# Startup layer norm with parameters broadcast on the tensor engine, and a block-diagonal form of the triangular solve in the RWKV branch

A Trainium2 kernel in Tile, reviewed for correctness before it was run.

## The reference

~~~python
import math
import jax, jax.numpy as jnp
from jax import lax
import numpy as np
D_MODEL = 1024
BATCH = 1
SEQ = 512
DEPTH = 2
BRANCH_WIDTH = D_MODEL // 2
N_BRANCH = 3
POOL_WINDOWS = (2, 4, 8, 16)
POOL_GROUPS = len(POOL_WINDOWS)
POOL_WIDTH = BRANCH_WIDTH
POOL_GROUP_DIM = POOL_WIDTH // POOL_GROUPS
DA_HEAD_DIM = 64
DA_WIDTH = BRANCH_WIDTH
DA_HEADS = DA_WIDTH // (2 * DA_HEAD_DIM)
Q_BLOCK = 128
REL_BUCKETS = 32
REL_MAX_DIST = 128
RW_WIDTH = BRANCH_WIDTH
RW_HEAD_DIM = 64
RW_HEADS = RW_WIDTH // RW_HEAD_DIM
DECAY_RANK = 64
ICLR_RANK = 64
GATE_RANK = 128
RW_LOW = 2 * DECAY_RANK + 2 * ICLR_RANK + GATE_RANK
RW_SHIFT_WIDTH = 3 * RW_WIDTH + RW_LOW
RW_SPLITS = [RW_WIDTH, 2 * RW_WIDTH, 3 * RW_WIDTH,
             3 * RW_WIDTH + 2 * DECAY_RANK, 3 * RW_WIDTH + 2 * DECAY_RANK + 2 * ICLR_RANK]
GN_EPS = 64e-5
IN_SPLITS = [POOL_WIDTH, POOL_WIDTH + DA_WIDTH, POOL_WIDTH + 2 * DA_WIDTH,
             POOL_WIDTH + 3 * DA_WIDTH, POOL_WIDTH + 3 * DA_WIDTH + RW_SHIFT_WIDTH]
D_IN = POOL_WIDTH + 3 * DA_WIDTH + RW_SHIFT_WIDTH + N_BRANCH * D_MODEL
D_FF = 4 * D_MODEL
LN_EPS = 1e-5
kernel_name = 'hybrid_pool_diffattn_rwkv7_encoder'
def layer_norm(x, g, b):
    xf = x.astype(jnp.float32)
    mu = jnp.mean(xf, axis=-1, keepdims=True)
    var = jnp.mean(jnp.square(xf - mu), axis=-1, keepdims=True)
    return ((xf - mu) * lax.rsqrt(var + LN_EPS) * g + b).astype(x.dtype)
def multiscale_pool(u, pool_w, pool_scale):
    b, s, _ = u.shape
    uf = u.astype(jnp.float32)
    csum = jnp.concatenate([jnp.zeros((b, 1, POOL_WIDTH), jnp.float32), jnp.cumsum(uf, axis=1)], axis=1)
    t = jnp.arange(s)
    means = []
    for gi, win in enumerate(POOL_WINDOWS):
        left = win // 2
        right = win - 1 - left
        hi = jnp.minimum(t + right + 1, s)
        lo = jnp.maximum(t - left, 0)
        cg = csum[..., gi * POOL_GROUP_DIM:(gi + 1) * POOL_GROUP_DIM]
        cnt = (hi - lo).astype(jnp.float32)[None, :, None]
        means.append((cg[:, hi] - cg[:, lo]) / cnt)
    pooled = jnp.stack(means, axis=2)
    mixed = (pooled - uf.reshape(b, s, POOL_GROUPS, POOL_GROUP_DIM)).astype(u.dtype)
    y = jnp.einsum('bsgc,gcd->bsgd', mixed, pool_w).reshape(b, s, POOL_WIDTH)
    return y * pool_scale
def rel_bucket(rel):
    half = REL_BUCKETS // 2
    max_exact = half // 2
    n = jnp.abs(rel)
    nf = jnp.maximum(n, 1).astype(jnp.float32)
    large = max_exact + (jnp.log(nf / max_exact) / math.log(REL_MAX_DIST / max_exact)
                         * (half - max_exact)).astype(jnp.int32)
    large = jnp.minimum(large, half - 1)
    return jnp.where(rel > 0, half, 0) + jnp.where(n < max_exact, n, large)
def diff_attention(q, k, v, lam_vecs, subln_g, rel_table, layer_idx):
    b, s, _ = q.shape
    dtype = q.dtype
    q = q.reshape(b, s, DA_HEADS, 2, DA_HEAD_DIM) * (DA_HEAD_DIM ** -0.5)
    k = k.reshape(b, s, DA_HEADS, 2, DA_HEAD_DIM)
    v = v.reshape(b, s, DA_HEADS, 2 * DA_HEAD_DIM)
    lam_init = 0.8 - 0.6 * math.exp(-0.3 * layer_idx)
    lf = lam_vecs.astype(jnp.float32)
    lam = jnp.exp(jnp.sum(lf[0] * lf[1])) - jnp.exp(jnp.sum(lf[2] * lf[3])) + lam_init
    n_blk = s // Q_BLOCK
    qb = q.reshape(b, n_blk, Q_BLOCK, DA_HEADS, 2, DA_HEAD_DIM).transpose(1, 0, 2, 3, 4, 5)
    k_pos = jnp.arange(s)
    def block(args):
        q_blk, start = args
        logits = jnp.einsum('bqhmd,bkhmd->bhmqk', q_blk, k).astype(jnp.float32)
        rel = k_pos[None, :] - (start + jnp.arange(Q_BLOCK))[:, None]
        bias = rel_table[rel_bucket(rel)].astype(jnp.float32)
        logits = logits + bias.transpose(2, 0, 1)[None, :, None]
        p = jax.nn.softmax(logits, axis=-1)
        attn = p[:, :, 0] - lam * p[:, :, 1]
        return jnp.einsum('bhqk,bkhd->bqhd', attn.astype(v.dtype), v)
    starts = jnp.arange(n_blk) * Q_BLOCK
    o = lax.map(block, (qb, starts))
    o = o.transpose(1, 0, 2, 3, 4).reshape(b, s, DA_HEADS, 2 * DA_HEAD_DIM).astype(jnp.float32)
    o = o * lax.rsqrt(jnp.mean(o * o, axis=-1, keepdims=True) + 1e-5) * subln_g
    o = o * (1.0 - lam_init)
    return o.reshape(b, s, DA_WIDTH).astype(dtype)
def centred_token_shift(z, mu_prev, mu_next):
    prev = jnp.pad(z, ((0, 0), (1, 0), (0, 0)))[:, :-1]
    nxt = jnp.pad(z, ((0, 0), (0, 1), (0, 0)))[:, 1:]
    return z + mu_prev * (prev - z) + mu_next * (nxt - z)
def wkv7_scan(r, w, k, v, kk, a, reverse):
    b, s, h, n = r.shape
    def step(state, inp):
        r_t, w_t, k_t, v_t, kk_t, a_t = inp
        sa = jnp.einsum('bhij,bhj->bhi', state, -kk_t)
        state = (state * w_t[:, :, None, :] + sa[..., None] * (kk_t * a_t)[:, :, None, :]
                 + v_t[..., None] * k_t[:, :, None, :])
        return state, jnp.einsum('bhij,bhj->bhi', state, r_t)
    xs = tuple(jnp.moveaxis(t, 1, 0) for t in (r, w, k, v, kk, a))
    _, y = lax.scan(step, jnp.zeros((b, h, n, n), jnp.float32), xs, reverse=reverse)
    return jnp.moveaxis(y, 0, 1)
def rwkv7_bidir(z, mu_prev, mu_next, w0, w2, a0, a2, g2, k_k, k_a, r_k, gn_g, gn_b):
    out_dtype = z.dtype
    b, s, _ = z.shape
    z = centred_token_shift(z.astype(jnp.float32), mu_prev, mu_next)
    r, k, v, lw, la, lg = jnp.split(z, RW_SPLITS, axis=-1)
    def heads(t):
        return t.reshape(t.shape[:-1] + (RW_HEADS, RW_HEAD_DIM))
    lw = lw.reshape(b, s, 2, DECAY_RANK)
    la = la.reshape(b, s, 2, ICLR_RANK)
    w_log = -jax.nn.softplus(-(w0 + jnp.einsum('bsdr,drc->bsdc', jnp.tanh(lw), w2))) - 0.5
    decay = heads(jnp.exp(-jnp.exp(w_log)))
    iclr = heads(jax.nn.sigmoid(a0 + jnp.einsum('bsdr,drc->bsdc', la, a2)))
    gate = jnp.matmul(jax.nn.sigmoid(lg), g2)
    rh, kh, vh = heads(r), heads(k), heads(v)
    kk = kh * heads(k_k)
    kk = kk / jnp.maximum(jnp.sqrt(jnp.sum(kk * kk, axis=-1, keepdims=True)), 1e-12)
    k_a_h = heads(k_a)
    def direction(d, reverse):
        a_d = iclr[:, :, d]
        k_d = kh * (1.0 + (a_d - 1.0) * k_a_h)
        return wkv7_scan(rh, decay[:, :, d], k_d, vh, kk, a_d, reverse)
    y = direction(0, False) + direction(1, True)
    mu = jnp.mean(y, axis=-1, keepdims=True)
    var = jnp.mean(jnp.square(y - mu), axis=-1, keepdims=True)
    y = ((y - mu) * lax.rsqrt(var + GN_EPS)).reshape(b, s, RW_WIDTH) * gn_g + gn_b
    bonus = jnp.sum(rh * kh * heads(r_k), axis=-1, keepdims=True) * vh
    out = (y + bonus.reshape(b, s, RW_WIDTH)) * gate
    return out.astype(out_dtype)
def hybrid_mixer(h, w_in, pool_w, pool_scale, da_lambda, da_subln_g, rel_bias,
                 rw_mu_prev, rw_mu_next, rw_w0, rw_w2, rw_a0, rw_a2, rw_g2, rw_k_k, rw_k_a, rw_r_k,
                 rw_gn_g, rw_gn_b, w_branch, b_gate, w_out, layer_idx):
    b, s, _ = h.shape
    p = jnp.einsum('bsd,de->bse', h, w_in)
    u, q, k, v, zr, gl = jnp.split(p, IN_SPLITS, axis=-1)
    y_a = multiscale_pool(u, pool_w, pool_scale)
    y_b = diff_attention(q, k, v, da_lambda, da_subln_g, rel_bias, layer_idx)
    y_c = rwkv7_bidir(zr, rw_mu_prev, rw_mu_next, rw_w0, rw_w2, rw_a0, rw_a2, rw_g2,
                      rw_k_k, rw_k_a, rw_r_k, rw_gn_g, rw_gn_b)
    ys = jnp.stack([y_a, y_b, y_c], axis=2)
    branch = jnp.einsum('bsnc,ncd->bsnd', ys, w_branch)
    gates = jax.nn.sigmoid(gl.reshape(b, s, N_BRANCH, D_MODEL) + b_gate)
    merged = jnp.sum(gates * branch, axis=2)
    return jnp.einsum('bsd,de->bse', merged, w_out)
def setup_inputs(seed: int = 0) -> dict:
    key = jax.random.key(seed)
    ks = iter(jax.random.split(key, 40))
    L = DEPTH
    W = BRANCH_WIDTH
    beta = (8.0 * DEPTH) ** -0.25
    def nrm(shape, scale):
        return scale * jax.random.normal(next(ks), shape, jnp.float32)
    def unif(shape, lo, hi):
        return jax.random.uniform(next(ks), shape, jnp.float32, lo, hi)
    return {
        'x': nrm((BATCH, SEQ, D_MODEL), 1.0),
        'ln0_g': 1.0 + nrm((D_MODEL,), 0.05),
        'ln0_b': nrm((D_MODEL,), 0.01),
        'w_in': nrm((L, D_MODEL, D_IN), D_MODEL ** -0.5),
        'pool_w': nrm((L, POOL_GROUPS, POOL_GROUP_DIM, POOL_GROUP_DIM), POOL_GROUP_DIM ** -0.5),
        'pool_scale': 1.0 + nrm((L, POOL_WIDTH), 0.05),
        'da_lambda': nrm((L, 4, DA_HEAD_DIM), 0.1),
        'da_subln_g': 1.0 + nrm((L, 2 * DA_HEAD_DIM), 0.05),
        'rel_bias': nrm((REL_BUCKETS, DA_HEADS), 0.5),
        'rw_mu_prev': unif((L, RW_SHIFT_WIDTH), 0.0, 0.5),
        'rw_mu_next': unif((L, RW_SHIFT_WIDTH), 0.0, 0.5),
        'rw_w0': unif((L, 2, RW_WIDTH), -5.0, 2.0),
        'rw_w2': nrm((L, 2, DECAY_RANK, RW_WIDTH), 0.5 * DECAY_RANK ** -0.5),
        'rw_a0': nrm((L, 2, RW_WIDTH), 0.1),
        'rw_a2': nrm((L, 2, ICLR_RANK, RW_WIDTH), ICLR_RANK ** -0.5),
        'rw_g2': nrm((L, GATE_RANK, RW_WIDTH), GATE_RANK ** -0.5),
        'rw_k_k': 0.85 + nrm((L, RW_WIDTH), 0.05),
        'rw_k_a': 1.0 + nrm((L, RW_WIDTH), 0.05),
        'rw_r_k': nrm((L, RW_WIDTH), 0.1),
        'rw_gn_g': 1.0 + nrm((L, RW_WIDTH), 0.05),
        'rw_gn_b': nrm((L, RW_WIDTH), 0.01),
        'w_branch': nrm((L, N_BRANCH, W, D_MODEL), beta * W ** -0.5),
        'b_gate': nrm((L, N_BRANCH, D_MODEL), 0.01),
        'w_out': nrm((L, D_MODEL, D_MODEL), beta * D_MODEL ** -0.5),
        'ln1_g': 1.0 + nrm((L, D_MODEL), 0.05),
        'ln1_b': nrm((L, D_MODEL), 0.01),
        'w_up': nrm((L, D_MODEL, D_FF), D_MODEL ** -0.5),
        'w_down': nrm((L, D_FF, D_MODEL), beta * D_FF ** -0.5),
        'ln2_g': 1.0 + nrm((L, D_MODEL), 0.05),
        'ln2_b': nrm((L, D_MODEL), 0.01),
    }
def reference(x, ln0_g, ln0_b, w_in, pool_w, pool_scale, da_lambda, da_subln_g, rel_bias,
              rw_mu_prev, rw_mu_next, rw_w0, rw_w2, rw_a0, rw_a2, rw_g2, rw_k_k, rw_k_a, rw_r_k,
              rw_gn_g, rw_gn_b, w_branch, b_gate, w_out, ln1_g, ln1_b, w_up, w_down, ln2_g, ln2_b):
    alpha = (2.0 * DEPTH) ** 0.25
    x = layer_norm(x, ln0_g, ln0_b)
    for l in range(DEPTH):
        mix = hybrid_mixer(x, w_in[l], pool_w[l], pool_scale[l], da_lambda[l], da_subln_g[l], rel_bias,
                           rw_mu_prev[l], rw_mu_next[l], rw_w0[l], rw_w2[l], rw_a0[l], rw_a2[l], rw_g2[l],
                           rw_k_k[l], rw_k_a[l], rw_r_k[l], rw_gn_g[l], rw_gn_b[l],
                           w_branch[l], b_gate[l], w_out[l], l)
        x = layer_norm(alpha * x + mix, ln1_g[l], ln1_b[l])
        hid = jnp.square(jax.nn.relu(jnp.einsum('bsd,df->bsf', x, w_up[l])))
        x = layer_norm(alpha * x + jnp.einsum('bsf,fd->bsd', hid, w_down[l]), ln2_g[l], ln2_b[l])
    return x
_drawn_inputs = setup_inputs
def setup_inputs(seed=0):
    import zlib
    import numpy as np
    out = dict(_drawn_inputs(seed))
    spreads = {}
    factors = {'ln0_b': 3.62,
     'pool_scale': 8.0,
     'da_lambda': 3.459,
     'da_subln_g': 8.0,
     'rw_w2': 8.0,
     'rw_a0': 8.0,
     'rw_a2': 2.898,
     'rw_k_k': 29.471,
     'rw_k_a': 8.0,
     'rw_r_k': 3.173,
     'rw_gn_g': 8.0,
     'rw_gn_b': 64.0,
     'b_gate': 8.0,
     'ln1_b': 3.668,
     'ln2_b': 3.774}
    for name, (base, spread) in spreads.items():
        noise = np.random.default_rng([zlib.crc32(name.encode()), seed]).standard_normal(out[name].shape)
        drawn = base * np.exp(spread * noise) if base else spread * noise
        out[name] = __import__('jax').numpy.asarray(drawn.astype(out[name].dtype))
    for name, factor in factors.items():
        out[name] = (out[name] * factor).astype(out[name].dtype)
    return out
~~~

## The kernel before

This version passed the check below.

Parts that the change does not touch are left out, as marked.

~~~python
import math
from contextlib import ExitStack
from itertools import chain, islice
import numpy as np
import concourse.bass as bass
import concourse.tile as tile
from concourse import mybir
F32 = mybir.dt.float32
F32R = mybir.dt.float32r
I32 = mybir.dt.int32
AF = mybir.ActivationFunctionType
ALU = mybir.AluOpType
AX = mybir.AxisListType
D = 1024
S = 512
DEPTH = 2
W = 512
NK = D // 128
NT = S // 128
DFF = 4096
NB = 3
HD = 64
C = 64
NC = S // C
SHIFT = 1920
GN_EPS = 64e-5
LN_EPS = 1e-5
ALPHA = (2.0 * DEPTH) ** 0.25
DECAY_C = math.exp(-0.5)
COL_U, COL_Q, COL_K, COL_V, COL_Z, COL_G = 0, 512, 1024, 1536, 2048, 3968
P_MP, P_MN, P_W0, P_A0, P_KK, P_KA, P_RK, P_GG, P_GB, P_PS, P_BG, P_SG = (
    0, 15, 30, 38, 46, 50, 54, 58, 62, 66, 70, 94)
N_PAR = 95
C_ID, C_CEN, C_MASK, C_BLK, C_ONE, C_EL, C_ER, C_I2 = 0, 128, 256, 384, 386, 388, 420, 452
N_CST = 516
N_SEL, S_BO = 640, 512
BANKS = {"d": 2, "l": 2, "t": 1, "c": 1, "a": 2}
ALL_BANKS = "dlatdlac"
FILL = (0.5, 25.0, 2.0, 1.55, 1.2, 6, 1.2)
# ... lines 40 to 80 left out
def weave(main, fill, ratio, start=0.0):
    m = f = 0.0
    for us in main:
        m += us
        while f < ratio * (m - start):
# ... lines 86 to 88 left out
            f += us
def alternate(one, other):
    for us in one:
        yield us
# ... lines 93 to 97 left out
class Enc:
# ... lines 99 to 101 left out
    def T(self, pool, shape, tag, bufs=None, dt=F32):
# ... lines 103 to 105 left out
        return pool.tile(shape, dt, name=f"{tag}_{self.n}", tag=tag, **kw)
    def acc(self, tag="d"):
        return self.T(self.ps, [128, 512], tag, BANKS[tag])
    def split(self, src, shape, pool, tag, bufs, eng=None):
        th, tl = (tag + "h", tag + "l") if isinstance(tag, str) else tag
        hi = self.T(pool, shape, th, bufs, F32R)
        lo = self.T(pool, shape, tl, bufs, F32R)
        self.nc.scalar.copy(hi, src)
        (eng or self.nc.vector).tensor_tensor(lo, src, hi, ALU.subtract)
        return hi, lo
    def wload(self, src, k, n):
        raw = self.T(self.P, [128, k, n], "wraw", 3)
        self.nc.sync.dma_start(raw, src.rearrange("(k p) c -> p k c", p=128))
        return raw
    def wsplit(self, raw, k, n, pool=None):
        return self.split(raw, [128, k, n], pool or self.P, "w", 2, self.lo_engine)
    def wtiles(self, src, ncols):
        for c0 in range(0, ncols, 128):
            raw = self.early.pop(0) if self.early else self.wload(src[:, c0:c0 + 128], NK, 128)
            yield self.wsplit(raw, NK, 128)
    def mm(self, *args, **kw):
        self.anchor = self.nc.tensor.matmul(*args, **kw).ins
    def block(self, calls, after):
        def dep(i, of, sync):
            kind = mybir.DependencyClass.Sync if sync else mybir.DependencyClass.NoSync
            self.tc.add_manual_dep(i, of.name, mybir.DependencyInfo(kind, mybir.DependencyReason.DATA), reason="block")
        for n, (args, kw) in enumerate(calls):
            i = self.nc.tensor.matmul(*args, **kw).ins
            if self.anchor is not None:
                dep(i, self.anchor, False)
            if n == 0:
                for of in after:
                    dep(i, of.ins, True)
            self.anchor = i
    def mm3(self, out, wh, wl, xh, xl, first, last):
        mm = self.nc.tensor.matmul
        mm(out, wh, xh, start=first, stop=False)
        mm(out, wh, xl, start=False, stop=False)
        mm(out, wl, xh, start=False, stop=last)
    def quarters(self, H, src):
        raw = self.wload(src, NK, 128).rearrange("p (b k) c -> p b (k c)", b=2)
        his, los = [], []
        for b in range(2):
            hi, lo = (self.T(H, [128, S], "hh", None, F32R) for _ in range(2))
            self.nc.scalar.copy(hi, raw[:, b])
            self.nc.gpsimd.tensor_tensor(lo, raw[:, b], hi, ALU.subtract)
            his.append(hi.rearrange("p (k c) -> p k c", k=4))
            los.append(lo.rearrange("p (k c) -> p k c", k=4))
        return his, los
    def dense_halves(self, wts, tags="dl"):
        wts = [next(wts) for _ in tags]
        pss = [self.acc(t) for t in tags]
        for h in range(2):
            t = slice(h * 256, h * 256 + 256)
            for ps, (wh, wl) in zip(pss, wts):
                for k in range(NK):
                    if isinstance(wh, list):
                        h, l = wh[k // 4][:, k % 4, :], wl[k // 4][:, k % 4, :]
                    else:
                        h, l = wh[:, k, :], wl[:, k, :]
                    self.mm3(ps[:, t], h, l, self.xh[:, k, t], self.xl[:, k, t], k == 0, k == NK - 1)
        return pss
    def dense(self, wt, tag="d"):
        ps = self.acc(tag)
        wh, wl = wt
        for k in range(NK):
            self.mm3(ps, wh[:, k, :], wl[:, k, :], self.xh[:, k, :], self.xl[:, k, :], k == 0, k == NK - 1)
        return ps
    def ln_params(self, L, g, b):
        gb = self.T(L, [128, 2, D], "lngb", 1)
        self.nc.sync.dma_start(gb[:, 0, :], g.partition_broadcast(128))
        self.nc.sync.dma_start(gb[:, 1, :], b.partition_broadcast(128))
        return gb
    def ln_tile(self, L, s, add, gb, it, eps, dst, transpose=True, banks="tc", bufs=2, pool=False):
        nc = self.nc
        V, A, G = nc.vector, nc.scalar, nc.gpsimd
        half = [slice(h * 512, h * 512 + 512) for h in range(2)]
        sm = self.T(L, [128, 2], "lnsm", bufs)
        y = self.T(L, [128, D], "lny", bufs)
        for h in range(2):
            if add is None:
                A.activation(y[:, half[h]], s[:, half[h]], AF.Identity, accum_out=sm[:, h:h + 1])
            else:
                V.tensor_tensor_reduce(s[:, half[h]], s[:, half[h]], add[h], op0=ALU.add, op1=ALU.add, scale=1.0,
                                       scalar=0.0, accum_out=sm[:, h:h + 1])
# ... lines 191 to 197 left out
        G.tensor_tensor(r, ve, self.mhalf, ALU.pow)
        for h in range(1 if pool else 2):
            V.scalar_tensor_tensor(y[:, half[h]], s[:, half[h]], nm, gb[:, 0, half[h]], ALU.add, ALU.mult)
        for h in range(2):
            if pool and h:
                G.tensor_scalar(s[:, half[h]], s[:, half[h]], nm, r, ALU.add, ALU.mult)
                G.tensor_tensor(s[:, half[h]], s[:, half[h]], gb[:, 0, half[h]], ALU.mult)
                G.tensor_tensor(s[:, half[h]], s[:, half[h]], gb[:, 1, half[h]], ALU.add)
            else:
                V.scalar_tensor_tensor(s[:, half[h]], y[:, half[h]], r, gb[:, 1, half[h]], ALU.mult, ALU.add)
            if dst is not None:
                nc.sync.dma_start(dst[it * 128:(it + 1) * 128, half[h]], s[:, half[h]])
            if transpose:
                ps = self.acc(banks[h])
                for k in range(4):
                    nc.tensor.transpose(ps[:, k * 128:(k + 1) * 128], s[:, (h * 4 + k) * 128:(h * 4 + k + 1) * 128],
                                        self.ident)
                pv = ps.rearrange("p (k t) -> p k t", k=4)
                xh = self.xh[:, h * 4:h * 4 + 4, it * 128:(it + 1) * 128]
                xl = self.xl[:, h * 4:h * 4 + 4, it * 128:(it + 1) * 128]
                A.copy(xh, pv)
                V.tensor_tensor(xl, pv, xh, ALU.subtract)
    def run(self):
        tc, nc, a = self.tc, self.nc, self.a
        V, A, G = nc.vector, nc.scalar, nc.gpsimd
        with ExitStack() as ctx:
            self.P = P = ctx.enter_context(tc.tile_pool(name="P", bufs=1))
            self.ps = ctx.enter_context(tc.tile_pool(name="ps", bufs=1, space=bass.MemoryType.PSUM))
            self.dr = ctx.enter_context(tc.tile_pool(name="dr", bufs=1, space=bass.MemoryType.DRAM))
            self.xh = self.T(P, [128, NK, S], "xh", dt=F32R)
            self.xl = self.T(P, [128, NK, S], "xl", dt=F32R)
            self.xs = self.T(self.dr, [S, D], "xs")
            self.sc = self.T(self.dr, [NC, 2, 128, 4, 5, C], "sc")
            self.bs = self.T(self.dr, [4, 1024], "bs")
            self.bvd = self.T(self.dr, [4, 128, S], "bvd")
            self.yad = self.T(self.dr, [4, 128, S], "yad")
            self.gd = self.T(self.dr, [2, NK, 128, S], "gd")
            self.lo_engine = G
            self.mhalf = self.T(P, [128, 1], "mhalf")
            G.memset(self.mhalf, -0.5)
            with tc.tile_pool(name="LW", bufs=1, side="right") as LW, tc.tile_pool(name="L0", bufs=1, side="right") as L:
                self.cst = cst = self.T(P, [128, N_CST], "cst")
                self.ident = cst[:, C_ID:C_ID + 128]
                ss, raws = [], []
                for it in range(NT):
                    ss.append(self.T(L, [128, D], "s", NT))
                    nc.sync.dma_start(ss[it], a["x"][0, it * 128:(it + 1) * 128, :])
                    if it == 0:
                        nc.scalar.dma_start(cst, a["cst"])
                    if it == 1:
                        gb = self.ln_params(L, a["ln0_g"], a["ln0_b"])
                    if it % 2:
                        raws += [self.wload(a["w_in"][0][:, COL_Z + i * 128:COL_Z + (i + 1) * 128], NK, 128)
                                 for i in ((12, 13), (14,))[it // 2]]
                for it in range(2):
                    self.ln_tile(L, ss[it], None, gb, it, LN_EPS, self.xs, banks=("tc", "ll")[it], bufs=NT, pool=it == 1)
                wts = [self.split(raws[i], [128, NK, 128], LW, "w", 3, G) for i in range(3)]
                for it in range(2, NT):
                    self.ln_tile(L, ss[it], None, gb, it, LN_EPS, self.xs, banks=("aa", "tc")[it - 2], bufs=NT)
                self.early = [self.wload(a["w_in"][0][:, COL_Z + i * 128:COL_Z + (i + 1) * 128], NK, 128) for i in (4, 0)]
                self.sel = self.T(P, [128, N_SEL], "sel", dt=F32R)
                sel = self.T(L, [128, N_SEL], "self")
                nc.sync.dma_start(sel, a["sel"])
                A.copy(self.sel, sel)
                self.par, self.lams = [], []
                self.params(0, self.T(L, [128, 128], "tmp", 1))
                self.lora_ps = self.dense_halves(iter(wts), "ddl")
            for l in range(DEPTH):
                self.layer(l)
    def params(self, l, tmp):
        nc, a, P = self.nc, self.a, self.P
        rows = tmp[:N_PAR, :128]
        for src, col, n in (
            (a["rw_mu_prev"][l], P_MP, 15), (a["rw_mu_next"][l], P_MN, 15),
            (a["rw_w0"][l].rearrange("d c -> (d c)"), P_W0, 8), (a["rw_a0"][l].rearrange("d c -> (d c)"), P_A0, 8),
            (a["rw_k_k"][l], P_KK, 4), (a["rw_k_a"][l], P_KA, 4), (a["rw_r_k"][l], P_RK, 4),
            (a["rw_gn_g"][l], P_GG, 4), (a["rw_gn_b"][l], P_GB, 4), (a["pool_scale"][l], P_PS, 4),
            (a["b_gate"][l].rearrange("n c -> (n c)"), P_BG, 24), (a["da_subln_g"][l], P_SG, 1),
        ):
            nc.sync.dma_start(rows[col:col + n, :], src.rearrange("(n c) -> n c", c=128))
        ps = self.acc("t")
        nc.tensor.transpose(ps[:, :N_PAR], rows, self.ident[:N_PAR, :N_PAR])
        par = self.T(P, [128, N_PAR + 19], f"par{l}")
        nc.vector.tensor_copy(par[:, :N_PAR], ps[:, :N_PAR])
        c0 = par[:, N_PAR:N_PAR + 15]
        nc.vector.tensor_tensor(c0, par[:, P_MP:P_MP + 15], par[:, P_MN:P_MN + 15], ALU.add)
        nc.vector.tensor_scalar(c0, c0, -1.0, 1.0, ALU.mult, ALU.add)
        for col, n in ((P_W0, 8), (P_A0, 8), (P_KA, 4), (P_BG, 24)):
            nc.vector.tensor_scalar(par[:, col:col + n], par[:, col:col + n], 0.5, None, ALU.mult)
        nc.vector.tensor_scalar(par[:, N_PAR + 15:N_PAR + 19], par[:, P_KA:P_KA + 4], -1.0, 1.0, ALU.mult, ALU.add)
        lam_init = 0.8 - 0.6 * math.exp(-0.3 * l)
        nc.vector.tensor_scalar(par[:, P_SG:P_SG + 1], par[:, P_SG:P_SG + 1], 1.0 - lam_init, None, ALU.mult)
        self.par.append(par)
    def lambdas(self, l, tmp):
        nc, a, P = self.nc, self.a, self.P
        lam_init = 0.8 - 0.6 * math.exp(-0.3 * l)
        lv = tmp[:, :256].rearrange("p (a b) -> p a b", a=4)
        nc.sync.dma_start(lv, a["da_lambda"][l].partition_broadcast(128))
        lp = tmp[:, 256:384].rearrange("p (a b) -> p a b", a=2)
        nc.vector.tensor_tensor(lp, lv[:, 0::2, :], lv[:, 1::2, :], ALU.mult)
        ls = tmp[:, 384:386]
        nc.vector.tensor_reduce(ls, lp, axis=AX.X, op=ALU.add)
        le = tmp[:, 386:388]
        nc.scalar.activation(le, ls, AF.Exp)
        lam = self.T(P, [128, 1], f"lam{l}")
        nc.vector.tensor_tensor(lam, le[:, 0:1], le[:, 1:2], ALU.subtract)
        nc.vector.tensor_scalar(lam, lam, lam_init, None, ALU.add)
        self.lams.append(lam)
    def position_bias(self, tmp):
        nc, a = self.nc, self.a
        oh, bv, rb = tmp[:32, :1024], tmp[64:68, :1024], tmp[:32, 1024:1028]
        nc.sync.dma_start(oh, a["oh"])
        nc.sync.dma_start(rb, a["rel_bias"])
        for h in range(2):
            ps = self.acc("t")
            nc.tensor.matmul(ps[:4, :], rb, oh[:, h * 512:(h + 1) * 512], start=True, stop=True)
            nc.vector.tensor_copy(bv[:, h * 512:(h + 1) * 512], ps[:4, :])
        nc.sync.dma_start(self.bs, bv)
    def pcol(self, i):
        return self.p[:, i:i + 1]
    def layer(self, l):
# ... lines 319 to 323 left out
        self.F = fs.enter_context(tc.tile_pool(name=f"F{l}", bufs=1))
        with tc.tile_pool(name=f"R{l}", bufs=1) as self.R, \
                tc.tile_pool(name=f"AT{l}", bufs=1, side="right") as self.AT:
            rt = ExitStack()
            with tc.tile_pool(name=f"X{l}", bufs=1, side="right") as self.RX:
                with tc.tile_pool(name=f"A{l}", bufs=1) as self.R1:
# ... lines 330 to 332 left out
                self.RT = rt.enter_context(tc.tile_pool(name=f"T{l}", bufs=1))
                with tc.tile_pool(name=f"B{l}", bufs=1) as self.R2:
# ... lines 335 to 342 left out
            with rt, tc.tile_pool(name=f"C{l}", bufs=1) as self.R3:
# ... lines 344 to 351 left out
        with tc.tile_pool(name=f"L{l}", bufs=1, side="right") as self.L:
            with tc.tile_pool(name=f"MR{l}", bufs=1, side="right") as MR:
# ... lines 354 to 359 left out
    def urgent(self, gen):
        while True:
            with self.tc.high_priority():
                us = next(gen, None)
# ... lines 364 to 366 left out
    def behind(self, gen):
        while True:
            with self.tc.issue_after(self.anchor):
                us = next(gen, None)
            if us is None:
                return
            yield us
    def dump(self, name, src):
        if name in self.dbg and self.l == 0:
            self.nc.sync.dma_start(self.dbg[name], src)
    def shift(self, ps, zi, pool, tag, bufs):
        V, A = self.nc.vector, self.nc.scalar
        z = self.T(pool, [128, S], tag, bufs)
        A.activation(z, ps, AF.Identity, scale=self.pcol(N_PAR + zi))
        V.scalar_tensor_tensor(z[:, 1:], ps[:, :S - 1], self.pcol(P_MP + zi), z[:, 1:], ALU.mult, ALU.add)
        V.scalar_tensor_tensor(z[:, :S - 1], ps[:, 1:], self.pcol(P_MN + zi), z[:, :S - 1], ALU.mult, ALU.add)
        return z
    def zcols(self, t0, n):
        src = self.a["w_in"][self.l]
        return self.wtiles(src[:, COL_Z + t0 * 128:COL_Z + (t0 + n) * 128], n * 128)
    def bcast(self, rows, j, tag="a"):
# ... lines 388 to 447 left out
    def norms(self, sq, rs):
        nc, R1 = self.nc, self.R1
        ps = self.acc("c")[:, :8].rearrange("p (t q) -> p t q", t=4)
        for t in range(4):
            nc.tensor.matmul(ps[:, t, :], sq[:, t * 128:(t + 1) * 128], self.cst[:, C_BLK:C_BLK + 2], start=True, stop=True)
        ve = self.T(R1, [128, 4, 2], "ve", 2)
        nc.vector.tensor_scalar(ve, ps, 1e-24, None, ALU.max)
        nc.gpsimd.tensor_tensor(rs[:, :, :2], ve, self.mhalf.unsqueeze(2).to_broadcast([128, 4, 2]), ALU.pow)
        ps = self.acc("c")[:, :128]
        nc.tensor.transpose(ps, rs.rearrange("p t q -> p (t q)"), self.ident)
        rows = self.split(ps, [128, 128], R1, ("rw", "rw"), 2)
        ps = self.acc("l")
        for t in range(4):
            for i in range(2):
                nc.tensor.matmul(ps[:, t * 128:(t + 1) * 128], self.sel[:, 128 * t:128 * t + 128], rows[i],
                                 start=i == 0, stop=i == 1)
        return ps
    def head_sums(self, x):
# ... lines 466 to 469 left out
        blk = self.sel[:, S_BO:S_BO + 128]
        self.nc.tensor.matmul(ps, blk, xh, start=True, stop=False)
        self.nc.tensor.matmul(ps, blk, xl, start=False, stop=True)
        return ps
    def lora_weights(self, w, src):
        V, A = self.nc.vector, self.nc.scalar
        raw = self.temp()
        self.nc.sync.dma_start(raw, src.rearrange("d r c -> (d r) c"))
        for d in range(2):
            r, o = slice(64 * d, 64 * d + 64), slice(64 - 64 * d, 128 - 64 * d)
            A.copy(w[d][r], raw[r])
            V.tensor_tensor(w[d][o], raw[r], w[d][r], ALU.subtract)
        return w
    def lora_inputs(self, tag, x):
        V, A = self.nc.vector, self.nc.scalar
        xs = [self.T(self.R1, [128, S], tag, 2, F32R) for _ in range(2)]
        xs += [self.T(self.AT, [128, S], "kl", 4, F32R) for _ in range(2)]
        for d in range(2):
            r, o = slice(64 * d, 64 * d + 64), slice(64 - 64 * d, 128 - 64 * d)
            A.copy(xs[d][r], x[r])
            A.copy(xs[d][o], x[r])
            V.tensor_tensor(xs[2 + d][r], x[r], xs[d][r], ALU.subtract)
            self.nc.gpsimd.memset(xs[2 + d][o].bitcast(F32), 0.0)
        return xs
    def lora(self, d, j, w, x):
        c = slice(128 * j, 128 * j + 128)
        ps = self.acc("a")
        self.nc.tensor.matmul(ps, w[d][:, c], x[d], start=True, stop=False)
        self.nc.tensor.matmul(ps, w[d][:, c], x[2 + d], start=False, stop=True)
        return ps
    def rw_direction(self, d, j, r, k, v, kk, tl, la, w2, a2):
        nc, R1 = self.nc, self.R1
        V, A, G, mm = nc.vector, nc.scalar, nc.gpsimd, nc.tensor.matmul
        pd = d * 4 + j
        def ch(x):
            return x.rearrange("p (c t) -> p c t", t=C)
        def rv(x):
            return x[:, ::-1] if d else x
        psw = self.lora(d, j, w2, tl)
        psa = self.lora(d, j, a2, la)
        ld = self.temp()
        A.activation(ld, psw, AF.Tanh, bias=self.pcol(P_W0 + pd), scale=0.5)
        ta = self.temp()
        A.activation(ta, psa, AF.Tanh, bias=self.pcol(P_A0 + pd), scale=0.5)
        V.tensor_scalar(ld, ld, -0.5 * DECAY_C, -0.5 * DECAY_C, ALU.mult, ALU.add)
        L = self.temp()
        V.tensor_tensor_scan(L, self.smask, rv(ld), 0.0, ALU.mult, ALU.add)
        dd = self.T(R1, [128, NC, C + 1], "dd", 2)
        G.memset(dd[:, :, 0:1], 1.0)
        A.activation(dd[:, :, 1:], ch(L), AF.Exp)
        di = L
        A.activation(di, L, AF.Exp, scale=-1.0)
        st = self.T(R1, [128, NC, 5, C], "st", 2)
        t1 = self.temp()
        V.scalar_tensor_tensor(t1, ta, 1.0, kk, ALU.add, ALU.mult)
        V.scalar_tensor_tensor(st[:, :, 0, :], ch(rv(t1)), -0.5, ch(di), ALU.mult, ALU.mult)
        A.activation(ta, ta, AF.Identity, scale=self.pcol(P_KA + j), bias=self.pcol(N_PAR + 15 + j))
        V.tensor_tensor(ta, ta, k, ALU.mult)
        G.tensor_tensor(st[:, :, 1, :], ch(rv(ta)), ch(di), ALU.mult)
        V.tensor_tensor(st[:, :, 2, :], ch(rv(kk)), dd[:, :, :C], ALU.mult)
        V.tensor_tensor(st[:, :, 3, :], ch(rv(r)), dd[:, :, 1:], ALU.mult)
        A.copy(st[:, :, 4, :], ch(rv(v)))
        A.copy(self.dc[:, :, pd], dd[:, :, C])
        nc.sync.dma_start(self.sc[:, d, :, j, :, :].rearrange("c p s x -> p c s x"), st)
        ps = self.acc("t")
        for c in range(NC):
            for q in range(2):
                h = slice(64 * q, 64 * q + 64)
                mm(ps[h, c * C:(c + 1) * C], st[h, c, 0, :], st[h, c, 2, :], start=True, stop=True)
        pv = ps.rearrange("p (c b t) -> p b c t", b=2, t=32)
        for b in range(2):
            mask = self.cst[:, C_MASK + 32 * b:C_MASK + 32 * b + 32].unsqueeze(1).to_broadcast([128, NC, 32])
            V.tensor_tensor(self.at[:, b, pd * 8:pd * 8 + 8, :], pv[:, b], mask, ALU.mult)
    def rw_solve(self):
        nc, R2, at = self.nc, self.R2, self.at
        V, A, G, mm = nc.vector, nc.scalar, nc.gpsimd, self.mm
        self.tt = tt = self.T(self.RT, [128, 64, C], "tt")
        self.first = [self.load_products(0, d) for d in range(2)]
        i2 = self.cst[:, C_I2:C_I2 + 64]
        for q in range(2):
            G.memset(tt[64 * q + 32:64 * q + 64, :, :32], 0.0)
        ab = self.T(R2, [128, 32, 2, 32], "x0", 1)
        tmp = at[:, 0].rearrange("p q t -> p (q t)")
        for g in range(8):
            ps = self.acc("a")
            for i in range(4):
                tl = g * 4 + i
                nc.tensor.transpose(ps[:, i * 128:(i + 1) * 128], at[:, :, :, tl].rearrange("p b q -> p (b q)"), self.ident)
            pv = ps.rearrange("p (t a s) -> p t a s", t=4, a=2)
            for b in range(2):
                h = slice(64 * b, 64 * b + 64)
                (V.tensor_copy if b else A.copy)(ab[h, g * 4:g * 4 + 4], pv[h, :, :, 32 * b:32 * b + 32])
            yield 0.7
        flat = ab.rearrange("p t a s -> p (t a s)")
        for q in range(2):
            V.memset(flat[:, 32 * q::65][:, :32], 1.0)
        def out(g):
            ps = self.acc("a")
            for i in range(4):
                nc.tensor.transpose(ps[:64, i * 128:(i + 1) * 128], ab[:, g * 4 + i].rearrange("p a s -> p (a s)"), self.ident)
            pv = ps.rearrange("p (t b q) -> p t b q", t=4, b=2)
            for q in range(2):
                for b in range(2):
                    r = slice(64 * q + 32 * b, 64 * q + 32 * b + 32)
                    A.copy(tt[r, :, 32 * b + 4 * g:32 * b + 4 * g + 4].rearrange("p q t -> p t q"),
                           pv[32 * q:32 * q + 32, :, b, :])
        for s in range(1, 31):
            n = 31 - s
            w = tmp[:, :n * 2 * s].rearrange("p (t a j) -> p t a j", t=n, a=2)
            V.tensor_tensor(w, ab[:, s + 1:, :, s].unsqueeze(3).to_broadcast([128, n, 2, s]),
                            ab[:, s, :, :s].unsqueeze(1).to_broadcast([128, n, 2, s]), ALU.mult)
            V.tensor_tensor(ab[:, s + 1:, :, :s], ab[:, s + 1:, :, :s], w, ALU.add)
            if s % 4 == 2:
                out(s // 4)
            yield 0.15 + n * s * 0.0042
        yield None
        tn = self.T(R2, [128, 64, 32], "x2", 1)
        for g in range(4):
            ps = self.acc("ac"[g % 2]).rearrange("p (j q) -> p j q", j=8)
            for q in range(2):
                for i in range(8):
                    mm(ps[64 * q:64 * q + 32, i, :], ab[:64, :, q, g * 8 + i], i2[:64], start=True, stop=True)
                lo = slice(64 * q, 64 * q + 32)
                (V.tensor_copy if q else A.copy)(tn[lo, :, g * 8:g * 8 + 8].rearrange("p q j -> p j q"), ps[lo])
            yield 1.0
        wt = self.T(R2, [128, 64, 32], "x0", 1)
        def first(g):
            ps = self.acc("a").rearrange("p (q j) -> p q j", q=16)
            for q in range(2):
                lo, hi = slice(64 * q, 64 * q + 32), slice(64 * q + 32, 64 * q + 64)
                for i in range(16):
                    mm(ps[hi, i, :], at[lo, 1, g * 16 + i, :], tn[lo, g * 16 + i, :], start=True, stop=True,
                       tile_position=(64 * q, 64 * q + 32))
                (V.tensor_copy if q else A.copy)(wt[hi, g * 16:g * 16 + 16, :], ps[hi])
        def second(g):
            ps = self.acc("ct"[g % 2]).rearrange("p (q j) -> p q j", q=16)
            for q in range(2):
                lo, hi = slice(64 * q, 64 * q + 32), slice(64 * q + 32, 64 * q + 64)
                for i in range(16):
                    mm(ps[lo, i, :], wt[hi, g * 16 + i, :], tt[hi, g * 16 + i, 32:], start=True, stop=True,
                       tile_position=(64 * q + 32, 64 * q))
                (V.tensor_copy if q else A.copy)(tt[lo, g * 16:g * 16 + 16, 32:], ps[lo])
        first(0)
        for g in range(4):
            if g < 3:
                first(g + 1)
            second(g)
            yield 2.5
    def load_products(self, c, d):
        nc = self.nc
        ch = self.T(self.RT, [128, 4 * 6 * C + C], "ch", 2)
        nc.gpsimd.memset(ch[:, 4 * 6 * C:], 0.0)
        cv = ch[:, :4 * 6 * C].rearrange("p (j s x) -> p j s x", j=4, s=6)
        nc.sync.dma_start(cv[:, :, 1:, :], self.sc[c, d])
        nc.sync.dma_start(cv[64:, :, 0, :], self.sc[c, d, 64:, :, 1, :])
        return ch
    def rw_chain(self):
        nc, R, R3 = self.nc, self.R, self.R3
        V, A, G = nc.vector, nc.scalar, nc.gpsimd
        tt = self.tt
        self.y = y = self.T(R3, [128, 4, S], "y")
        i2 = self.cst[:, C_I2:C_I2 + 64]
        halves = (slice(0, 64), slice(64, 128))
        items = [(pd, q, halves[q]) for pd in range(8) for q in range(2)]
        one = dict(start=True, stop=True)
        self.anchor = None
        def bank(tag="a"):
            return self.acc(tag).rearrange("p (a b) -> p a b", a=8)
        def suv_tile():
            return self.T(R3, [128, 8, 2, C], "suv", 2)
        suv = suv_tile()
        G.memset(suv[0:64, :, 0, :], 0.0)
        G.memset(suv[64:128, :, 1, :], 0.0)
        st = self.T(R3, [128, 8, C], "s", 1)
        G.memset(st, 0.0)
        mk = [self.cst[:, C_MASK + 64 * i:C_MASK + 64 * i + 64] for i in range(2)]
        def load(c):
            chs = [self.first[d] if c == 0 else self.load_products(c, d) for d in range(2)]
            def cols(pd, s, n):
                o = (pd % 4 * 6 + s) * C
                return chs[pd // 4][:, o:o + n * C]
            return cols
        def load_pb(c):
            pb = self.T(R3, [128, 2, 8, C], "pb", 1)
            for d in range(2):
                for q in range(2):
                    nc.sync.dma_start(pb[halves[q], q, d * 4:d * 4 + 4, :], self.sc[c, d, halves[q], :, 2, :])
            return pb
# ... lines 658 to 662 left out
        def rows(pb, cols, rq, g, after):
            pss = [self.acc("a").rearrange("p (a b x) -> p a b x", a=4, b=2) for q in range(2)]
            self.block([((pss[q][:, i], cols(g * 4 + i, 1 - q, 2)[h], cols(g * 4 + i, 3, 2)[h]), one)
                        for i in range(4) for q, h in enumerate(halves)], after)
            ends = []
            for q in range(2):
                ps, o = pss[q], halves[1 - q]
                ends += [V.tensor_tensor(pb[o, q, g * 4:g * 4 + 4, :], ps[o, :, 0, :],
                                         mk[0][o].unsqueeze(1).to_broadcast([64, 4, C]), ALU.mult),
# ... lines 672 to 674 left out
        def turned(cols, s, after):
            pss = [bank() for q in range(2)]
            self.block([((pss[q][:, pd, :], cols(pd, s[q], 2)[h], i2[h]), dict(one, is_transpose=True))
                        for pd, q, h in items], after)
            return pss
        def keys(cols, after):
            qk = [self.T(R3, [128, 8, C], f"qk{q}", 1) for q in range(2)]
            return qk, [A.copy(qk[q], ps) for q, ps in enumerate(turned(cols, (1, 0), after))]
        def values(cols, suv, after):
            pss = turned(cols, (4, 5), after)
            return [A.copy(suv[halves[1 - q], :, q, :], pss[q][halves[1 - q]]) for q in range(2)]
        def rq_tiles():
            return [self.T(R3, [128, 8, C], f"rq{q}", 2) for q in range(2)]
# ... lines 688 to 695 left out
        yield 1.3
        ss, ys = [], []
        for c in range(NC):
            more = c < NC - 1
            ps = bank("c")
            self.block([((ps[h, pd, :], pb[:, q, pd, :], suv[:, pd, q, :]), one) for pd, q, h in items], r0 + r1 + vs + ss)
            x = self.T(R3, [128, 8, C], "x", 1)
            xs = [A.copy(x[:, :4], ps[:, :4]), V.tensor_copy(x[:, 4:], ps[:, 4:])]
            rs = r0 + r1
            if more:
                suvn, cols, pb, rqn = suv_tile(), load(c + 1), load_pb(c + 1), rq_tiles()
            yield 2.6
            ps, psy = bank("c"), bank("t")
            self.block([((ps[h, pd, :], tt[h, pd * 8 + c, :], x[h, pd, :]), one) for pd, q, h in items]
                       + [((psy[h, pd, :], st[h, pd, :], rr[h, pd, :]), dict(start=pd == 0, stop=False))
                          for pd, q, h in items], xs + ys)
            us = [A.copy(suv[halves[0], :, 0, :], ps[halves[0]]), V.tensor_copy(suv[halves[1], :, 1, :], ps[halves[1]])]
            if more:
# ... lines 714 to 717 left out
            if more:
                ps = bank("c")
                two = [((ps[h, pd, :], qk[q][:, pd, :], suv[:, pd, q, :]), one) for pd, q, h in items] + two
            self.block(two, us + rs + ks)
            if more:
                V.tensor_tensor(st, ps, st, ALU.add)
                V.tensor_tensor(st, st, self.dc[:, c, :].unsqueeze(2).to_broadcast([128, 8, C]), ALU.mult)
                ss = [A.copy(suvn[halves[q], :, q, :], st[halves[q]]) for q in range(2)]
                r1 = rows(pb, cols, rqn, 1, r0)
                qk, ks = keys(cols, r1)
            ys = []
            for d in range(2):
                cc = NC - 1 - c if d else c
                o = y[:, :, cc * C:(cc + 1) * C]
                if d:
                    o = o[:, :, ::-1]
                src = psy[:, d * 4:d * 4 + 4, :]
                ys.append(A.copy(o, src) if c < NC // 2 else V.tensor_tensor(o, src, o, ALU.add))
            yield 2.6
            if more:
# ... lines 738 to 743 left out
    def rw_out(self, part):
        nc, a, l, R3, F, y = self.nc, self.a, self.l, self.R3, self.F, self.y
        V, A, G, mm = nc.vector, nc.scalar, nc.gpsimd, self.mm if part else nc.tensor.matmul
        banks = iter(("aactacat", "llllllll")[part == 0])
        def pick(x):
# ... lines 749 to 971 left out
    def pool_load(self):
        self.ya = []
        for g in range(0, 4, 2):
# ... lines 975 to 978 left out
            yield 0.1
    def gate(self, n, m, gw, dst):
        ps = self.acc()
        wh, wl = next(gw)
# ... lines 983 to 989 left out
    def gates(self, n):
# ... lines 991 to 994 left out
        for m in range(NK):
            g = self.gc[m] if n == 2 else self.T(self.F, [128, S], "f2", 3)
            yield from self.gate(n, m, gw, g)
            if n < 2:
                self.nc.sync.dma_start(self.gd[n, m], g)
    def branch_weights(self, n, m, pool=None):
        raw = self.wload(self.a["w_branch"][self.l, n][:, m * 128:m * 128 + 256], 4, 256)
        wh, wl = self.wsplit(raw, 4, 256, pool)
        return [(wh[:, :, c:c + 128], wl[:, :, c:c + 128]) for c in (0, 128)]
    def merge(self, n):
        nc, F = self.nc, self.F
        V = nc.vector
# ... lines 1007 to 1024 left out
    def merge_last(self):
        V = self.nc.vector
        ws, pss, self.mgr = [], [], []
        def products(m, k, part=None):
            (wh, wl), (yh, yl), ps = ws[m], self.yc[k], pss[m]
            if part is not None:
# ... lines 1031 to 1056 left out
    def merged(self, m, ps):
        V, g = self.nc.vector, self.gc[m]
        V.scalar_tensor_tensor(g, g, 1.0, ps, ALU.add, ALU.mult)
        G = self.nc.gpsimd
        (G, V)[m % 2].tensor_tensor(self.mg[m], self.mg[m], g, ALU.add)
        self.mgr.append(self.split(self.mg[m], [128, S], self.MR, "mr", NK, (V, G)[m % 2]))
    def token_tiles(self, X, xs, src, r0, finish, ahead):
        wr = []
        for k2 in range(0, 4, 2):
# ... lines 1066 to 1076 left out
    def project(self):
        nc, a, l, tc, L = self.nc, self.a, self.l, self.tc, self.L
        V = nc.vector
# ... lines 1080 to 1100 left out
        with tc.tile_pool(name=f"W{l}", bufs=1) as X:
# ... lines 1102 to 1106 left out
    def mlp(self):
        nc, a, l, tc, L = self.nc, self.a, self.l, self.tc, self.L
        V, A = nc.vector, nc.scalar
        last = l == DEPTH - 1
        NF = DFF // 128 // 2
        with tc.tile_pool(name=f"H{l}", bufs=1) as H, tc.tile_pool(name=f"M{l}", bufs=1) as M:
# ... lines 1113 to 1166 left out
_INS = ['x', 'ln0_g', 'ln0_b', 'w_in', 'pool_w', 'pool_scale', 'da_lambda', 'da_subln_g', 'rel_bias',
        'rw_mu_prev', 'rw_mu_next', 'rw_w0', 'rw_w2', 'rw_a0', 'rw_a2', 'rw_g2', 'rw_k_k', 'rw_k_a', 'rw_r_k',
        'rw_gn_g', 'rw_gn_b', 'w_branch', 'b_gate', 'w_out', 'ln1_g', 'ln1_b', 'w_up', 'w_down', 'ln2_g', 'ln2_b']
_OUTS = [((1, 512, 1024), 'float32')]
def kernel(**inputs):
# ... lines 1172 to 1178 left out
    for name, a in {**{n: inputs[n] for n in _INS}, **constants()}.items():
        a = _np.ascontiguousarray(a)
        arrays[f"in_{name}_dram"] = a
        args[name] = nc.dram_tensor(f"in_{name}_dram", a.shape, _mybir.dt.from_np(a.dtype), kind="ExternalInput").ap()
    outs = []
    for i, (shape, dtype) in enumerate(_OUTS):
        dt = _mybir.dt.from_np(_np.dtype(dtype))
        outs.append(nc.dram_tensor(f"out_{i}_dram", shape, dt, kind="ExternalOutput").ap())
# ... lines 1187 to 1192 left out
~~~

## The change

The start of the kernel now loads the first layer norm's gain and bias as one row each. Matmuls against a row of ones spread them over 128 partitions, and the `x` tiles arrive on two DMA queues. In `rw_solve`, the 32-wide off-diagonal products of four matrices are packed into one 128x128 block-diagonal stationary operand, so each of the two product stages needs 32 full-array matmuls instead of 128 small ones. The inverse rows leave through four full 128x128 transposes per group. The spent `at` buffer is reused for the first block-diagonal operand and for the upper-left inverses.

~~~diff
--- before.py
+++ after.py
@@ -237,24 +237,33 @@
             G.memset(self.mhalf, -0.5)
             with tc.tile_pool(name="LW", bufs=1, side="right") as LW, tc.tile_pool(name="L0", bufs=1, side="right") as L:
                 self.cst = cst = self.T(P, [128, N_CST], "cst")
                 self.ident = cst[:, C_ID:C_ID + 128]
-                ss, raws = [], []
+                row = self.T(L, [1, 2, D], "lnrow", 1)
+                one = self.T(L, [1, 128], "one", 1)
+                G.memset(one, 1.0)
+                for i, n in enumerate(("ln0_g", "ln0_b")):
+                    nc.scalar.dma_start(row[:, i, :], a[n].rearrange("(o c) -> o c", o=1))
+                ss = [self.T(L, [128, D], "s", NT) for _ in range(NT)]
+                raws = []
                 for it in range(NT):
-                    ss.append(self.T(L, [128, D], "s", NT))
-                    nc.sync.dma_start(ss[it], a["x"][0, it * 128:(it + 1) * 128, :])
-                    if it == 0:
+                    (nc.scalar if it % 2 else nc.sync).dma_start(ss[it], a["x"][0, it * 128:(it + 1) * 128, :])
+                    if it == 1:
                         nc.scalar.dma_start(cst, a["cst"])
-                    if it == 1:
-                        gb = self.ln_params(L, a["ln0_g"], a["ln0_b"])
-                    if it % 2:
-                        raws += [self.wload(a["w_in"][0][:, COL_Z + i * 128:COL_Z + (i + 1) * 128], NK, 128)
-                                 for i in ((12, 13), (14,))[it // 2]]
+                raws = [self.wload(a["w_in"][0][:, COL_Z + i * 128:COL_Z + (i + 1) * 128], NK, 128) for i in (12, 13, 14)]
+                gb = self.T(L, [128, 2, D], "lngb", 1)
+                for i in range(2):
+                    for h in range(2):
+                        c = slice(h * 512, h * 512 + 512)
+                        ps = self.acc("dlad"[2 * i + h])
+                        nc.tensor.matmul(ps, one, row[:, i, c], start=True, stop=True)
+                        (V.tensor_copy if h else A.copy)(gb[:, i, c], ps)
                 for it in range(2):
-                    self.ln_tile(L, ss[it], None, gb, it, LN_EPS, self.xs, banks=("tc", "ll")[it], bufs=NT, pool=it == 1)
-                wts = [self.split(raws[i], [128, NK, 128], LW, "w", 3, G) for i in range(3)]
+                    self.ln_tile(L, ss[it], None, gb, it, LN_EPS, self.xs, banks=("tc", "ll")[it], bufs=NT)
+                wts = [self.split(raws[0], [128, NK, 128], LW, "w", 3, V)]
                 for it in range(2, NT):
                     self.ln_tile(L, ss[it], None, gb, it, LN_EPS, self.xs, banks=("aa", "tc")[it - 2], bufs=NT)
+                wts += [self.split(raws[i], [128, NK, 128], LW, "w", 3, G) for i in (1, 2)]
                 self.early = [self.wload(a["w_in"][0][:, COL_Z + i * 128:COL_Z + (i + 1) * 128], NK, 128) for i in (4, 0)]
                 self.sel = self.T(P, [128, N_SEL], "sel", dt=F32R)
                 sel = self.T(L, [128, N_SEL], "self")
                 nc.sync.dma_start(sel, a["sel"])
@@ -547,10 +556,21 @@
         self.first = [self.load_products(0, d) for d in range(2)]
         i2 = self.cst[:, C_I2:C_I2 + 64]
         for q in range(2):
             G.memset(tt[64 * q + 32:64 * q + 64, :, :32], 0.0)
+        bds = [at[:, 0].rearrange("p (g c) x -> p g (c x)", c=4), self.T(R2, [128, 16, 128], "x1", 1)]
+        quarters = [(u, q, slice(32 * u, 32 * u + 32)) for u in range(4) for q in range(2)]
+        def diagonal(h):
+            G.memset(bds[h], 0.0)
+            for u, q, r in quarters:
+                (A.copy if u % 2 else G.tensor_copy)(
+                    bds[h][r].rearrange("p (n q) x -> p n q x", q=2)[:, :, q, 32 * u:32 * u + 32],
+                    at[64 * q:64 * q + 32, 1, 16 * u + 8 * h:16 * u + 8 * h + 8, :])
+        diagonal(1)
         ab = self.T(R2, [128, 32, 2, 32], "x0", 1)
-        tmp = at[:, 0].rearrange("p q t -> p (q t)")
+        t11 = at[:, 1].rearrange("p (n u) t -> p n u t", u=4)
+        t22 = self.T(R2, [128, 16, 2, 32], "x2", 1)
+        tmp = self.T(R2, [128, 480], "w", 1)
         for g in range(8):
             ps = self.acc("a")
             for i in range(4):
                 tl = g * 4 + i
@@ -559,63 +579,71 @@
             for b in range(2):
                 h = slice(64 * b, 64 * b + 64)
                 (V.tensor_copy if b else A.copy)(ab[h, g * 4:g * 4 + 4], pv[h, :, :, 32 * b:32 * b + 32])
             yield 0.7
+        diagonal(0)
+        for q in range(2):
+            G.memset(t11[64 * q + 32:64 * q + 64], 0.0)
         flat = ab.rearrange("p t a s -> p (t a s)")
         for q in range(2):
             V.memset(flat[:, 32 * q::65][:, :32], 1.0)
         def out(g):
             ps = self.acc("a")
             for i in range(4):
-                nc.tensor.transpose(ps[:64, i * 128:(i + 1) * 128], ab[:, g * 4 + i].rearrange("p a s -> p (a s)"), self.ident)
-            pv = ps.rearrange("p (t b q) -> p t b q", t=4, b=2)
-            for q in range(2):
-                for b in range(2):
+                nc.tensor.transpose(ps[:, i * 128:(i + 1) * 128],
+                                    ab[:, g * 8 + 2 * i:g * 8 + 2 * i + 2].rearrange("p e a s -> p (e a s)"), self.ident)
+            pv = ps.rearrange("p (t b q) -> p b q t", t=4, b=2)
+            for b in (1, 0):
+                for q in range(2):
                     r = slice(64 * q + 32 * b, 64 * q + 32 * b + 32)
-                    A.copy(tt[r, :, 32 * b + 4 * g:32 * b + 4 * g + 4].rearrange("p q t -> p t q"),
-                           pv[32 * q:32 * q + 32, :, b, :])
+                    for e in range(2):
+                        src = pv[64 * e + 32 * q:64 * e + 32 * q + 32, b]
+                        dst = tt[r, :, 32 + 8 * g + e:40 + 8 * g:2]
+                        if b == 0:
+                            src = src.rearrange("p (u n) t -> p u n t", u=4)
+                            dst = t11[r, :, :, 8 * g + e:8 * g + 8:2].rearrange("p n u t -> p u n t")
+                        (V.tensor_copy if g == 3 and e else A.copy)(dst, src)
         for s in range(1, 31):
             n = 31 - s
             w = tmp[:, :n * 2 * s].rearrange("p (t a j) -> p t a j", t=n, a=2)
             V.tensor_tensor(w, ab[:, s + 1:, :, s].unsqueeze(3).to_broadcast([128, n, 2, s]),
                             ab[:, s, :, :s].unsqueeze(1).to_broadcast([128, n, 2, s]), ALU.mult)
             V.tensor_tensor(ab[:, s + 1:, :, :s], ab[:, s + 1:, :, :s], w, ALU.add)
-            if s % 4 == 2:
-                out(s // 4)
+            if s % 8 == 6:
+                out(s // 8)
             yield 0.15 + n * s * 0.0042
         yield None
-        tn = self.T(R2, [128, 64, 32], "x2", 1)
+        tn = self.T(R2, [128, 16, 2, 32], "x0", 1)
         for g in range(4):
-            ps = self.acc("ac"[g % 2]).rearrange("p (j q) -> p j q", j=8)
-            for q in range(2):
-                for i in range(8):
-                    mm(ps[64 * q:64 * q + 32, i, :], ab[:64, :, q, g * 8 + i], i2[:64], start=True, stop=True)
-                lo = slice(64 * q, 64 * q + 32)
-                (V.tensor_copy if q else A.copy)(tn[lo, :, g * 8:g * 8 + 8].rearrange("p q j -> p j q"), ps[lo])
+            ps = self.acc("a")
+            for i in range(4):
+                nc.tensor.transpose(ps[:, i * 128:(i + 1) * 128],
+                                    t11[:, g * 4 + i].rearrange("p u t -> p (u t)"), self.ident)
+            (V.tensor_copy if g % 2 else A.copy)(tn[:, g * 4:g * 4 + 4],
+                                                 ps.rearrange("p (n q s) -> p n q s", n=4, q=2)[:, :, :, :32])
             yield 1.0
-        wt = self.T(R2, [128, 64, 32], "x0", 1)
-        def first(g):
-            ps = self.acc("a").rearrange("p (q j) -> p q j", q=16)
-            for q in range(2):
-                lo, hi = slice(64 * q, 64 * q + 32), slice(64 * q + 32, 64 * q + 64)
-                for i in range(16):
-                    mm(ps[hi, i, :], at[lo, 1, g * 16 + i, :], tn[lo, g * 16 + i, :], start=True, stop=True,
-                       tile_position=(64 * q, 64 * q + 32))
-                (V.tensor_copy if q else A.copy)(wt[hi, g * 16:g * 16 + 16, :], ps[hi])
-        def second(g):
-            ps = self.acc("ct"[g % 2]).rearrange("p (q j) -> p q j", q=16)
-            for q in range(2):
-                lo, hi = slice(64 * q, 64 * q + 32), slice(64 * q + 32, 64 * q + 64)
-                for i in range(16):
-                    mm(ps[lo, i, :], wt[hi, g * 16 + i, :], tt[hi, g * 16 + i, 32:], start=True, stop=True,
-                       tile_position=(64 * q + 32, 64 * q))
-                (V.tensor_copy if q else A.copy)(tt[lo, g * 16:g * 16 + 16, 32:], ps[lo])
-        first(0)
-        for g in range(4):
-            if g < 3:
-                first(g + 1)
-            second(g)
+        def products(rhs, h, tag):
+            ps = self.acc(tag).rearrange("p (g x) -> p g x", g=16)
+            rhs = rhs[:, 8 * h:8 * h + 8].rearrange("p n q x -> p (n q) x")
+            for i in range(16):
+                mm(ps[:, i, :], bds[h][:, i, :], rhs[:, i, :], start=True, stop=True)
+            return ps
+        for u, q, r in quarters:
+            (V.tensor_copy if q else A.copy)(t22[r, :, q, :], tt[64 * q + 32:64 * q + 64, 16 * u:16 * u + 16, 32:])
+        pss = [products(tn, h, "a") for h in range(2)]
+        yield 2.5
+        for h in range(2):
+            for u in range(4):
+                r = slice(32 * u, 32 * u + 32)
+                (V.tensor_copy if u % 2 else A.copy)(bds[h][r, :, r], pss[h][r])
+            ps = products(t22, h, "ct"[h]).rearrange("p (n q) x -> p n q x", q=2)
+            for u, q, r in quarters:
+                p0 = 16 * u + 8 * h
+                (V.tensor_copy if q else A.copy)(tt[64 * q:64 * q + 32, p0:p0 + 8, 32:], ps[r, :, q, :])
             yield 2.5
+        for q in range(2):
+            r = slice(64 * q, 64 * q + 32)
+            (V.tensor_copy if q else A.copy)(tt[r, :, :32].rearrange("p (u n) t -> p n u t", u=4), t11[r])
     def load_products(self, c, d):
         nc = self.nc
         ch = self.T(self.RT, [128, 4 * 6 * C + C], "ch", 2)
         nc.gpsimd.memset(ch[:, 4 * 6 * C:], 0.0)
~~~

## The check

The check is the build for the chip, then a run in the instruction-level simulator with its race detector on. The run must end, and the outputs must be finite and agree with the reference within bounds. The ways it can end:

A. it passes
B. a data race: two accesses to the same memory (SBUF, PSUM or DRAM) that nothing orders, a PSUM bank conflict among them
C. a semaphore race: a wait that different increments can meet, or an increment or clear that is not ordered with a wait and can change what the wait sees
D. deadlock or hang: instructions wait on each other for ever, whether the build finds the cycle, the simulator stops, or the run times out
E. NaN or inf turns up in an output or on the way
F. wrong values: finite, but they differ from the reference by more than the check allows
G. a read of memory that was never written or still holds another tile's data, or an access out of bounds
H. the build refuses the kernel: no space, an operand or instruction that the hardware rules do not allow, or a check of the builder such as low-precision accumulation
I. the chip stops the program with an error

## The review, before the run

**Layout of the solve.**
- After the first transposes, `ab[64b+p, t, a, s]` holds the diagonal block of matrix `p`, half `a`.
- `out(g)` transposes rows `8g+2i+e`, so PSUM partition `64e+32a+s`, column `128i+64b+p`, holds entry `[s, t]`.
- The destination `32+8g+e:40+8g:2` has four columns for either `e`, and `8g+e:8g+8:2` likewise. Over four groups all 32 columns are written.
- `out` runs at s = 6, 14, 22, 30. Row t is final after step t-1, so rows up to 7, 15, 23 and 31 are ready.

**Products.**
- `diagonal(h)` puts A12 of `p = 16u+8h+n` at block `u`, index `2n+q`. `tn[32u+t, n, q, s]` is T11[s, t].
- `products(tn, h)` therefore gives (T11·A12) transposed in quadrant `u`.
- Written back through `bds[h][r, :, r]`, it contracts with `t22` to T11·A12·T22, as the old `first`/`second` did.
- The store at `p0 = 16u+8h` and the final `(u n) -> n u` copy use the same numbering.
- Off-diagonal blocks stay zero from the memset.

**Reuse of `at`.**
- `at[:, 0]` is cleared by `diagonal(0)` after all eight transpose groups, and scratch has moved to the `w` tile.
- `at[:, 1]` is read by both `diagonal` calls before `out` overwrites its rows `64q..64q+31`. The memset covers the other rows.
- These are views of one tile, so recorded accesses order them.
- `w` needs at most 16·2·15 = 480 elements, exactly its size.
- `tn` takes slot `x0` after the last transposes of `ab`, with no later use of `ab`.

**Uninitialised reads.** `t22`, `tn`, `t11` and both `bds` are fully written before a matmul reads them.

**PSUM.**
- Each `products` call fills one 2 KiB bank with sixteen single-shot matmuls in disjoint columns. Clearing written-bits does not clear data (the Trainium skill, "PSUM — Partial Sum Buffer"), so this is safe.
- Both `a` banks now stay live across `yield 2.5`. A filler that wants an `a` bank must wait for reads traced later. Those reads depend only on the `tn` products and `bds`, not on the filler, so no cycle closes.
- Readers on two engines take different quadrants or are serialised.

**Cross-partition copies.** The `G.tensor_copy` calls move between starts 0 and 64, SBUF to SBUF, with 32 partitions each. No GpSimd operand lies in PSUM.

**Startup.**
- `one` is [1,128] and `row[:, i, c]` is [1,512], so the matmul broadcasts with K = 1 and N = 512, one bank. Banks `d, l, a, d` fit the counts.
- The copies fill all of `gb`.
- Three `wraw` slots hold three weights. The two early loads wait for the splits, which do not depend on them.
- Four `s` slots hold four tiles.

**Space.**
- The solve pool goes from 16 KiB (`x0` + `x2`) to about 22 KiB (8 + 8 + 4 + 1.9).
- The startup pool gains about 8.5 KiB and remains well below the partition size.
- The rest of the layer's budget is not visible, but the pool that precedes the solve appears larger.

**Numerics.** fp32 matmuls as before. The added terms are exact zeros times finite values.

**Least trusted place.** The `tn` loop used `mm = self.mm`, which set `self.anchor`. It now calls `nc.tensor.transpose`, which does not, so the anchor is first renewed by `products(tn, 0)` after four yields. If the hidden layer code weaves `self.behind(...)` there, layer 0 could reach `issue_after(self.anchor)` with no anchor and stop the build. In layer 1 a stale anchor only weakens ordering. The visible code does not show that pairing.

A 0.68, B 0.04, C 0.01, D 0.05, E 0.02, F 0.04, G 0.03, H 0.12, I 0.01

Forecast: A

## The result

The version passed the check. It also gave the right result on a Trainium2 chip.

## Which parts matter

Each of these was run through the same check:

- the change without its part at lines 241 to 257 (from `ss, raws = [], []`) of the kernel before: passed the check
- the change without its part at lines 582 to 618 (from `if s % 4 == 2:`) of the kernel before: was refused by the build ("IndexError: slice (Some(32), Some(34), None) for dimension 1 is out of range [0, 32] for [128, 32, 2, 32] /   line 83, in weave: for us in main: /   line 372, in urgent: us = next(gen, None)")

## Why

The least forgiving place is the reuse of `at`. Its half `at[:, 1]` first holds the off-diagonal blocks, on rows `64 * q:64 * q + 32`. `diagonal(1)` reads them before the eight transpose groups. `diagonal(0)` reads them after those groups, because its target `bds[0]` is `at[:, 0]`, which the groups still read.

Only later does `out` write T11 over those rows through `t11 = at[:, 1].rearrange(...)`. All of these are views of one tile, so Tile derives the order from code order.

A slip here would be ordered and still wrong. With `diagonal(0)` above the loop, the memset would erase the upper-left blocks before they were transposed. With the old `tmp = at[:, 0]` kept, the scratch products would overwrite `bds[0]`. Both slips would most likely give finite wrong values; neither was run.

The scratch now has its own tile of 480 elements. The largest product, `n * 2 * s`, is 480 at s = 15 and at s = 16, so it fits exactly.

The trigger and the row count of `out` must change together. The new body reads `ab[:, g * 8 + 2 * i:g * 8 + 2 * i + 2]`, eight rows per call, so `s % 8 == 6` with `s // 8` gives g = 0 to 3 at s = 6, 14, 22 and 30. Row t is final after step t-1, so the last row each call needs (7, 15, 23, 31) is ready.

The run without the part from `if s % 4 == 2:` on shows the coupling. At s = 18 the old trigger calls `out(4)`, and with i = 0 the slice is 32 to 34 on a dimension of 32. That is the IndexError the build gave. Earlier calls, such as `out(0)` at s = 2, would also have taken rows before they were final, but the build stopped first.

The packed products keep one numbering throughout. Matrix `p = 16u + 8h + n` sits in block `u` at index `2n + q`:
- `diagonal` reads `16 * u + 8 * h`.
- `t11` splits `(n u)` while its source splits `(u n)`.
- `t22` reads `16 * u:16 * u + 16`.
- The store uses `p0 = 16 * u + 8 * h`.

The first product leaves T11·A12 transposed. `bds[h][r, :, r]` makes it the stationary operand, and the second product gives T11·A12·T22. The zeros written by `G.memset(bds[h], 0.0)` keep the four matrices apart, because the second stage rewrites only the diagonal blocks.

`tn` takes slot `x0` from `ab`. The last reads of `ab` are in `out(3)`, at s = 30, before the first write of `tn`. The old loop read `ab` while writing `tn`, which therefore needed a slot of its own. The new loop reads `t11` instead.

At startup the broadcast is one matmul per half row, K = 1 and N = 512, in banks d, l, a, d. The three weight splits do not depend on `self.early`, so the two later `wraw` loads can get slots. The run without the startup part from `ss, raws = [], []` on also passed, so the solve does not depend on it.

The evidence leaves some things open. The refused run stopped at the slice, so it does not test the product code on its own. The pass shows that no missing anchor stopped the build, but how `behind` is paired with `rw_solve` is in lines left out.

## On a chip

This version also gave the right result on a Trainium2 chip. One thing the printed code leaves open rests on the Trainium skill's "GPSIMD Engine Reference": consecutive Pool instructions do not hold the eight cores against each other, and of the four `G.tensor_copy` calls that follow `G.memset(bds[h], 0.0)`, two write the same tile from other partitions. The waits emitted there are not shown.

## The review in hindsight

The forecast was right. The deciding steps were the reuse order of `at`, the count "`out` runs at s = 6, 14, 22, 30", and the numbering `16u+8h+n` followed from `diagonal` to the final store. The refused run confirms how tightly that count is tied to the new `out`.

The anchor was named as the least trusted place; it caused no failure, and its pairing sits in lines left out.

One step held but was stated too briefly: "Readers on two engines take different quadrants or are serialised." In the last copies of each trip, `(V.tensor_copy if q else A.copy)(tt[64 * q:64 * q + 32, p0:p0 + 8, 32:], ps[r, :, q, :])`, both engines read the same bank and the same quadrant `r`. That place rests wholly on Tile's serialisation, and the review did not single it out. The back-to-back GpSimd memset and copies into `bds[h]` were also not examined for ordering.

## What to carry to other kernels

When a step is regrouped, recompute its trigger and its index range together: here the eight-row `out` with the old four-row trigger ran past the tile at g = 4 and the build refused it. When a spent buffer is given a new role, list each old read and each new write in code order, since derived dependencies enforce that order whether or not it is the right one. When several small matrices are packed into one block-diagonal operand, follow one matrix index through every pack, product and unpack.
